# A change to a kernel

A Trainium2 kernel in Tile. Each change is traced through the code before it is run; then its result is given, and at the end why.

## The inputs

From the reference program:

~~~python
D_MODEL = 1024
BATCH = 1
SEQ = 1024
DEPTH = 1
N_HEADS = 8
N_KV_HEADS = 2
HEAD_DIM = 64
Q_WIDTH = N_HEADS * HEAD_DIM
KV_WIDTH = N_KV_HEADS * HEAD_DIM
ROPE_THETA = 500000.0
ROT_FRACTION = 4
IDX_HEADS = 8
IDX_DIM = 64
IDXQ_WIDTH = IDX_HEADS * IDX_DIM
TOPK_MAX = 256
Q_BLOCK = 128
CONV_DIM = 512
CONV_WIDTH = 3
N_BRANCHES = 2
IN_SPLIT_SIZES = (Q_WIDTH, KV_WIDTH, KV_WIDTH, IDXQ_WIDTH, IDX_DIM, IDX_HEADS,
                  CONV_DIM, CONV_DIM, CONV_DIM, N_BRANCHES * D_MODEL)
IN_WIDTH = Q_WIDTH + 2 * KV_WIDTH + IDXQ_WIDTH + IDX_DIM + IDX_HEADS + 3 * CONV_DIM + N_BRANCHES * D_MODEL
N_GROUPS = 4
EXPERTS_PER_GROUP = 8
N_EXPERTS = N_GROUPS * EXPERTS_PER_GROUP
EXPERT_TOPK = 2
D_EXPERT = 512
EXPERT_BLOCK = 128
LN_EPS = 1e-5
DEEPNORM_ALPHA = (2 * DEPTH) ** 0.25
DEEPNORM_BETA = (8 * DEPTH) ** -0.25
kernel_name = "hybrid_dsa_shortconv_hmoe_block"
_drawn_inputs = setup_inputs
def setup_inputs(seed: int = 0) -> dict:
    key = jax.random.key(seed)
    ks = jax.random.split(key, 20)
    nrm = jax.random.normal
    L = DEPTH
    v_lo = Q_WIDTH + KV_WIDTH
    v_hi = v_lo + KV_WIDTH
    w_in = nrm(ks[1], (L, D_MODEL, IN_WIDTH), jnp.float32) * D_MODEL ** -0.5
    w_in = w_in.at[:, :, v_lo:v_hi].multiply(DEEPNORM_BETA)
    return {
        "x": nrm(ks[0], (BATCH, SEQ, D_MODEL), jnp.float32),
        "w_in": w_in,
        "gate_bias": 0.01 * nrm(ks[2], (L, N_BRANCHES * D_MODEL), jnp.float32),
        "w_attn_up": nrm(ks[3], (L, Q_WIDTH, D_MODEL), jnp.float32) * Q_WIDTH ** -0.5 * DEEPNORM_BETA,
        "w_conv_up": nrm(ks[4], (L, CONV_DIM, D_MODEL), jnp.float32) * CONV_DIM ** -0.5 * DEEPNORM_BETA,
        "conv_w": nrm(ks[5], (L, CONV_WIDTH, CONV_DIM), jnp.float32) * CONV_WIDTH ** -0.5,
        "w_out": nrm(ks[6], (L, D_MODEL, D_MODEL), jnp.float32) * D_MODEL ** -0.5 * DEEPNORM_BETA,
        "ln1_g": 1.0 + 0.02 * nrm(ks[7], (L, D_MODEL), jnp.float32),
        "ln1_b": 0.02 * nrm(ks[8], (L, D_MODEL), jnp.float32),
        "router_group_w": nrm(ks[9], (L, D_MODEL, N_GROUPS), jnp.float32) * D_MODEL ** -0.5,
        "router_group_b": 0.01 * nrm(ks[10], (L, N_GROUPS), jnp.float32),
        "router_expert_w": nrm(ks[11], (L, N_GROUPS, D_MODEL, EXPERTS_PER_GROUP), jnp.float32) * D_MODEL ** -0.5,
        "router_expert_b": 0.01 * nrm(ks[12], (L, N_GROUPS, EXPERTS_PER_GROUP), jnp.float32),
        "w_gate_e": nrm(ks[13], (L, N_EXPERTS, D_MODEL, D_EXPERT), jnp.float32) * D_MODEL ** -0.5,
        "w_up_e": nrm(ks[14], (L, N_EXPERTS, D_MODEL, D_EXPERT), jnp.float32) * D_MODEL ** -0.5,
        "w_down_e": nrm(ks[15], (L, N_EXPERTS, D_EXPERT, D_MODEL), jnp.float32) * D_EXPERT ** -0.5 * DEEPNORM_BETA,
        "ln2_g": 1.0 + 0.02 * nrm(ks[16], (L, D_MODEL), jnp.float32),
        "ln2_b": 0.02 * nrm(ks[17], (L, D_MODEL), jnp.float32),
    }
def setup_inputs(seed=0):
    import zlib
    import numpy as np
    out = dict(_drawn_inputs(seed))
    spreads = {}
    factors = {'gate_bias': 41.528,
     'w_attn_up': 3.267,
     'router_group_b': 8.0,
     'router_expert_b': 21.19,
     'ln2_g': 8.152,
     'ln2_b': 8.206}
    for name, (base, spread) in spreads.items():
        noise = np.random.default_rng([zlib.crc32(name.encode()), seed]).standard_normal(out[name].shape)
        drawn = base * np.exp(spread * noise) if base else spread * noise
        out[name] = __import__('jax').numpy.asarray(drawn.astype(out[name].dtype))
    for name, factor in factors.items():
        out[name] = (out[name] * factor).astype(out[name].dtype)
    return out
~~~

## The kernel

This version passes the check below. Parts that the changes do not touch are left out, as marked.

~~~python
import math
from contextlib import ExitStack, contextmanager
import numpy as np
import concourse.bass as bass
import concourse.tile as tile
from concourse import mybir
F32 = mybir.dt.float32
F32R = mybir.dt.float32r
I16 = mybir.dt.int16
U16 = mybir.dt.uint16
I32 = mybir.dt.int32
AF = mybir.ActivationFunctionType
OP = mybir.AluOpType
AX = mybir.AxisListType
P = 128
S = 1024
D = 1024
KT = D // P
NB = S // P
NH = 8
HD = 64
NE = 32
DE = 512
TOPK = 256
LN_EPS = 1e-5
ALPHA = 2.0 ** 0.25
NEG = -1.0e30
NOVF = 15
QUOTA = {"w": 5, "c": 8, "a": 3, "g": 3}
LATE = 20000
AHEAD = 2
BATCH = 6
SPARE = (5, 6, 11, 16, 21, 26)
SPAGES = 8
PREFETCH = 6
FINE = 10
ORDER = (2, 3, 6, 7, 0, 1, 4, 5)
EARLY_OUT = 5
OUT_STEP = 2
SIG = 2
ATH = 1
OHB = 8
LO0 = 2
ATAG = "c"
OUT_AT = 3
NT = 3
LAST = 4
DVE_NORM = (7,)
POOL_NORM = ()
FAST = ()
FINISH = {8: (5, 7), 9: (6,), 10: ()}
YTAG = {29: "aa", 30: "ac", 31: "cw"}
MINFILL = 400.
MINFILL0 = 800.
FILLEND = 32
ET = mybir.EngineType
class PageList:
    def __init__(self, pages):
        self.pages = pages
    def __getitem__(self, key):
        return self.pages[key[1] // 2][:, key[1] % 2]
def build(tc, I, out):
    nc = tc.nc
    es = ExitStack()
    PSUM = bass.MemoryType.PSUM
    const = es.enter_context(tc.tile_pool(name="const", bufs=1))
    dram = es.enter_context(tc.tile_pool(name="dram", bufs=1, space=bass.MemoryType.DRAM))
    ot_d = dram.tile([P, 4, S], F32, name="ot_d")
    qn_d = dram.tile([S, 512], F32, name="qn_d")
    ga_d = dram.tile([8, P, S], F32, name="ga_d")
    gc_d = dram.tile([8, P, S], F32, name="gc_d")
    h1_d = dram.tile([S, D], F32, name="h1_d")
    y_d = dram.tile([S, D], F32, name="y_d")
    def iota(shape, pattern, base, mult, name, pool=None):
        t = (pool or const).tile(shape, F32, name=name)
        nc.gpsimd.iota(t, pattern=pattern, base=base, channel_multiplier=mult,
                       allow_small_or_imprecise_dtypes=True)
        return t
    diff = iota([P, P], [[1, P]], 0, -1, "diff")
    ident = const.tile([P, P], F32, name="ident")
    nc.vector.tensor_scalar(ident, diff, 0.0, None, op0=OP.is_equal)
    identr = const.tile([P, P], F32R, name="identr")
    nc.vector.tensor_copy(identr, ident)
    bias01 = const.tile([P, 2 * P], F32, name="bias01")
    nc.vector.memset(bias01, 0.0)
    nc.vector.tensor_scalar(bias01[:, P:], diff, 0.0, NEG, op0=OP.is_gt, op1=OP.mult)
    wis = const.tile([P, NB, 8], F32, name="wis")
    big = es.enter_context(tc.tile_pool(name="big", bufs=4))
    pg = es.enter_context(tc.tile_pool(name="pg", bufs=1))
    def page(name, shape=(P, 1024), dt=F32, tag="w"):
        return pg.tile(list(shape), dt, name=name, tag=tag, bufs=QUOTA[tag])
    def prio(offset):
        @contextmanager
        def g():
            tc.cur_priority += offset
            yield
            tc.cur_priority -= offset
        return g()
    def chunk(name, shape, dt=F32R):
        return big.tile(list(shape), dt, name=name, tag="er")
    def part(name, shape, tag, bufs, dt=F32, pool=None):
        return (pool or kv).tile(list(shape), dt, name=name, tag=tag, bufs=bufs)
    exps = {}
    def split(src, hi, lo, hi_eng="act", lo_eng="dve"):
        if hi_eng == "act":
            exps["last"] = nc.scalar.activation(hi, src, AF.Copy).ins
        else:
            nc.vector.tensor_copy(hi, src)
        eng = nc.vector if lo_eng == "dve" else nc.gpsimd
        eng.tensor_tensor(lo, src, hi.bitcast(F32), op=OP.subtract)
    def load_split(src, r, h, l, lo_eng="dve"):
        nc.sync.dma_start(r, src)
        split(r, h, l, lo_eng=lo_eng)
    def mm3(ps, sh, sl, mh, ml, start, stop):
        nc.tensor.matmul(ps, sh, mh, start=start, stop=False)
        nc.tensor.matmul(ps, sh, ml, start=False, stop=False)
        return nc.tensor.matmul(ps, sl, mh, start=False, stop=stop).ins
    dp = ExitStack()
    ps = dp.enter_context(tc.tile_pool(name="ps", bufs=2, space=PSUM))
    def psf(name, shape=(P, 512), tag="f", dt=F32):
        return ps.tile(list(shape), dt, name=name, tag=tag, bufs={"f": 2, "l": 3, "tr": 2, "pv": 1}[tag])
    d0 = ExitStack()
    kv = d0.enter_context(tc.tile_pool(name="kv", bufs=1))
    def load_pair(name, i, cols, tag, w, rtag="w"):
        r = page("wr", [P, 2, cols], tag=rtag)
        h = page("wh", [P, 2, cols], F32R, tag)
        l = page("wl", [P, 2, cols], F32R, tag)
        load_split(I[name][:, 2 * i:2 * i + 2], r, h, l)
        w[0].extend((h[:, 0], h[:, 1]))
        w[1].extend((l[:, 0], l[:, 1]))
# ... lines 131 to 143 left out
    cosb = const.tile([P, NB, 16], F32, name="cosb")
    nc.sync.dma_start(cosb, I["rope"][0])
    sinb = const.tile([P, NB, 16], F32, name="sinb")
    nc.sync.dma_start(sinb, I["rope"][1])
    gbias = const.tile([P, 16], F32, name="gbias")
    nc.sync.dma_start(gbias, I["gate_bias"])
    cw = const.tile([P, 4, 3], F32, name="cw")
    nc.sync.dma_start(cw, I["conv_w"])
    kT = kv.tile([P, 3, S], F32R, name="kT")
    kiT = [page("kiT", dt=F32R, tag="g") for _ in range(2)]
    vhl = kv.tile([P, NB, 2, P], F32R, name="vhl")
    def load_nat(name, cols, tags):
        w = [], []
        for i in range(4):
            load_pair(name, i, cols, tags[i], w, "wg"[i % 2])
        return w
    def proj_nat(w, cols, t):
        p = psf("pj")
        for k in range(KT):
            mm3(p[:, :cols], xh[k][:, t * P:(t + 1) * P], xl[k][:, t * P:(t + 1) * P], w[0][k], w[1][k],
                k == 0, k == KT - 1)
        return p
    def rope(n, t, heads):
        c = cosb[:, t, :][:, None, :].to_broadcast([P, heads, 16])
        s0 = sinb[:, t, 0:8][:, None, :].to_broadcast([P, heads, 8])
        s1 = sinb[:, t, 8:16][:, None, :].to_broadcast([P, heads, 8])
        a = kv.tile([P, 8, 16], F32, name="ropea", tag="ropea", bufs=1)
        b = kv.tile([P, 8, 16], F32, name="ropeb", tag="ropeb", bufs=1)
        a, b = a[:, :heads], b[:, :heads]
        nc.gpsimd.tensor_tensor(b[:, :, 0:8], n[:, :, 8:16], s0, op=OP.mult)
        nc.gpsimd.tensor_tensor(b[:, :, 8:16], n[:, :, 0:8], s1, op=OP.mult)
        nc.gpsimd.tensor_tensor(a, n[:, :, 0:16], c, op=OP.mult)
        nc.gpsimd.tensor_tensor(n[:, :, 0:16], a, b, op=OP.add)
    def stack(n, flip=0):
        st = page("st", [P, NH, 2, HD], F32R, "a")
        n3 = n.rearrange("p (h d) -> p h d", h=NH)
        for a, h0, h1 in ((0, 0, NH - flip), (1, NH - flip, NH)):
            if h1 > h0:
                nc.vector.tensor_copy(st[:, h0:h1, a], n3[:, h0:h1])
                nc.gpsimd.tensor_tensor(st[:, h0:h1, 1 - a], n3[:, h0:h1], st[:, h0:h1, a].bitcast(F32),
                                        op=OP.subtract)
        return st
    def stack_T(st, qT, half):
        tr = psf("tr", (P, 4, P), "tr", F32R)
        for h in range(4):
            nc.tensor.transpose(tr[:, h], st[:, 4 * half + h].rearrange("p a d -> p (a d)"), identr)
        nc.scalar.activation(qT[:, 4 * half:4 * half + 4], tr, AF.Copy)
# ... lines 191 to 204 left out
        st = page("kst", [P, 5, P], F32R, "a")
# ... lines 206 to 212 left out
        tr = psf("tr", (P, 4, P), "tr", F32R)
# ... lines 214 to 217 left out
        tr = psf("tr", (P, 4, P), "tr", F32R)
# ... lines 219 to 222 left out
    for t in range(2, NB):
# ... lines 224 to 227 left out
        st = stack(qn)
        qT = page("qiT", [P, NH, P], F32R, "a")
        for half in range(2):
            stack_T(st, qT, half)
        L = (t + 1) * P
        sc = kv.tile([P, L], F32, name=f"score{t}")
# ... lines 234 to 255 left out
    junk = kv.tile([P, S], U16, name="junk")
    keys = kv.tile([P, 18 * P], U16, name="keys")
    def topk(blocks):
        ng = len(blocks)
        V = nc.vector
        def tmp(name, dt=F32):
            return const.tile([P, ng], dt, name=f"{name}{blocks[0]}")
        cnt, acc, neg, sg, off, need = [tmp(n) for n in ("cnt", "acc", "neg", "sg", "off", "need")]
        hi, lo, msk = [tmp(n, I32) for n in ("thi", "tlo", "msk")]
        L = [(t + 1) * P for t in blocks]
        key = [keys[:, sum(L[:i]):sum(L[:i + 1])] for i in range(ng)]
        def count(op, dt, c, o):
            for i in range(ng):
                V.tensor_scalar(junk[:, :L[i]], key[i].bitcast(dt), c[:, i:i + 1], None, op0=op, op1=OP.add,
                                accum_out=o[:, i:i + 1])
        def descend(name, base, dt, above=None):
            c = tmp(name)
            V.memset(c, base + 32768.0)
            for bit in range(15, -1, -1):
                count(OP.is_ge, dt, c, cnt)
                if above is not None:
                    V.tensor_tensor(cnt, cnt, above, op=OP.add)
                step = float(1 << bit)
                V.tensor_scalar(acc, cnt, TOPK - 0.5, step, op0=OP.is_ge, op1=OP.mult)
                V.scalar_tensor_tensor(c, acc, -step / 2 if bit else -1.0, c, op0=OP.add, op1=OP.add)
            return c
# ... lines 282 to 287 left out
        above = tmp("above")
        count(OP.is_gt, I16, th, above)
        V.tensor_scalar(neg, th, 0.0, None, op0=OP.is_lt)
        V.tensor_scalar(sg, neg, -2.0, 1.0, op0=OP.mult, op1=OP.add)
        V.tensor_scalar(off, neg, 65535.0, None, op0=OP.mult)
# ... lines 293 to 299 left out
        V.tensor_scalar(msk, neg, 32767.0, None, op0=OP.mult)
        V.tensor_tensor(hi, hi, msk, op=OP.bitwise_xor)
        V.tensor_scalar(hi, hi, 16, None, op0=OP.logical_shift_left)
        V.tensor_tensor(tl, tl, sg, op=OP.mult)
        V.tensor_tensor(lo, tl, off, op=OP.add)
        V.tensor_tensor(hi, hi, lo, op=OP.bitwise_or)
        for i, t in enumerate(blocks):
            s = score[t]
            T = hi.bitcast(F32)[:, i:i + 1]
# ... lines 309 to 316 left out
    def load_col(j, rtag="a"):
        r = page("cr", [P, KT, P], tag=rtag)
        h = page("ch", [P, KT, P], F32R)
        l = page("cl", [P, KT, P], F32R)
        load_split(I["w_ct"][j], r, h, l, "pool")
        return h, l
    def proj_col(j, use):
        h, l = load_col(j)
        for n in range(2):
            c = slice(n * 512, n * 512 + 512)
            p = psf("pc")
            for k in range(KT):
                mm3(p, h[:, k], l[:, k], xh[k][:, c], xl[k][:, c], k == 0, k == KT - 1)
            use(p, c)
    def load_up(name, j, late=False):
        w = page("uw", [P, 2, 4, P], F32R)
        r = page("ur", [P, 4, P], tag="a") if late else part("ur", [P, 4, P], "u", 2)
        load_split(I[name][j], r, w[:, 0], w[:, 1], "pool")
        return w
    convh, convl = [], []
    conv_y = {}
    def conv_in(i):
        cc = page("cc", tag="g")
        proj_col(3 * i, lambda p, c: nc.scalar.activation(cc[:, c], p, AF.Copy))
        proj_col(3 * i + 1, lambda p, c: nc.vector.tensor_tensor(cc[:, c], p, cc[:, c], op=OP.mult))
        y = page("y", tag="g")
        nc.vector.tensor_scalar(y, cc, cw[:, i, 2:3], None, op0=OP.mult)
        nc.vector.scalar_tensor_tensor(y[:, 1:], cc[:, :S - 1], cw[:, i, 1:2], y[:, 1:], op0=OP.mult, op1=OP.add)
        nc.vector.scalar_tensor_tensor(y[:, 2:], cc[:, :S - 2], cw[:, i, 0:1], y[:, 2:], op0=OP.mult, op1=OP.add)
        conv_y[i] = y
    def conv_out(i):
        y = conv_y[i]
        h = page("convh", dt=F32R, tag="c")
        l = page("convl", dt=F32R, tag="c")
        def gated(p, c):
            nc.vector.tensor_tensor(y[:, c], p, y[:, c], op=OP.mult)
            split(y[:, c], h[:, c], l[:, c], lo_eng="pool")
        proj_col(3 * i + 2, gated)
        convh.append(h)
        convl.append(l)
    def up_half(uw, xh, xl, n, p):
        for k in range(4):
            yield mm3(p, uw[:, 0, k], uw[:, 1, k], xh(k), xl(k), k == 0, k == 3)
    def gconv_tile(j):
        uw = load_up("w_cu", j)
        g = page("g", tag="g")
        proj_col(12 + j, lambda p, c: nc.scalar.activation(g[:, c], p, AF.Sigmoid, bias=gbias[:, 8 + j:9 + j],
                                                           scale=1.0))
        for n in range(2):
            c = slice(n * 512, n * 512 + 512)
            p = psf("pu")
            for _ in up_half(uw, lambda k: convh[k][:, c], lambda k: convl[k][:, c], n, p):
                pass
            nc.vector.tensor_tensor(g[:, c], p, g[:, c], op=OP.mult)
        nc.sync.dma_start(gc_d[j], g)
# ... lines 372 to 386 left out
    def load_att(i, c, h, l, tag):
        load_split(ot_d[:, 2 * i:2 * i + 2, c], page("ar", [P, 2, 512], tag=tag)[:, :, :c.stop - c.start], h, l)
    def merge(n):
        for _ in range(2):
            mt.append(chunk("mt", [P, 8, 2, 256]))
        ah, al = att[n]
        c = slice(n * 512, n * 512 + 512)
        for j in range(8):
            uw = load_up("w_au", j, n == 1)
            gg = page("gg", [P, 2, 512], tag="g")
            nc.sync.dma_start(gg[:, 0], ga_d[j][:, c])
            ggs.append(nc.sync.dma_start(gg[:, 1], gc_d[j][:, c]).ins)
            p = psf("pu")
            for k, m in enumerate(up_half(uw, lambda k: ah[:, k], lambda k: al[:, k], n, p)):
                if k == SIG:
                    with tc.issue_after(exps["ph"]), tc.issue_after(exps["exp"]):
                        nc.scalar.activation(gg[:, 0], gg[:, 0], AF.Sigmoid, bias=gbias[:, j:j + 1], scale=1.0)
                if k == 3:
                    nc.vector.tensor_tensor(gg[:, 0], p, gg[:, 0], op=OP.mult)
                    nc.vector.tensor_tensor(gg[:, 1], gg[:, 0], gg[:, 1], op=OP.add)
                    for q in range(2):
                        split(gg[:, 1, q * 256:(q + 1) * 256], mt[2 * n + q][:, j, 0], mt[2 * n + q][:, j, 1])
                yield
# ... lines 410 to 417 left out
    def att_query(b):
        qn = part("aqn", [P, 512], "ah", 2)
        nc.sync.dma_start(qn, qn_d[b * P:(b + 1) * P, :])
        st = stack(qn, 4)
        qTs[b] = page("qT", [P, NH, P], F32R, "a")
        for half in range(2):
            yield 512
            stack_T(st, qTs[b], half)
    probs = {}
    def att_probs(b, hp):
        L = (b + 1) * P
# ... lines 429 to 462 left out
        def products(k0, n):
            ph, pl = halves[k0]
            for i, w in enumerate((ph, pl)):
                for kk in range(n):
                    k = k0 + kk
                    nc.tensor.matmul(o, vhl[:, k, g], w[:, kk].rearrange("p a q -> p (a q)"), start=k + i == 0,
                                     stop=k == b and i == 1)
# ... lines 470 to 502 left out
    for i in range(FILLEND):
        const_w = MINFILL if i >= 8 else MINFILL0
        if i < len(units):
            L = (units[i][0] + 1) * P
# ... lines 507 to 513 left out
    for _ in att_query(0):
        pass
    for i in range(len(units) + AHEAD):
# ... lines 517 to 527 left out
        while gens:
            for gn in list(gens):
                cost = next(gn, None)
                if cost is None:
                    gens.remove(gn)
                    continue
                if done == 1 and i >= len(units):
                    fill = merge(0)
                    done = 2
                if done == 2:
                    next(fill, None)
                    continue
                credit += ratio * (cost + (MINFILL if i >= 8 else MINFILL0))
                while credit > 0:
                    credit -= 1536
                    if next(fill, 0) == 0 and done == 0:
                        done = 1
                        a = chunk("att0", [P, 2, 4, 512])
# ... lines 546 to 549 left out
    ath = [page("ath", [P, 2, 512], F32R, "c") for _ in range(4)]
    with tc.issue_after(exps["ph"]):
        for i in range(2):
            split(ar[i][:, :, :384], ath[i][:, :, :384], ath[2 + i][:, :, :384])
# ... lines 554 to 556 left out
    for _ in fill:
        pass
    d0.close()
    ovr = es.enter_context(tc.tile_pool(name="ovr", bufs=1, side="right"))
    sp = es.enter_context(tc.tile_pool(name="sp", bufs=SPAGES, side="right"))
    dr = ExitStack()
    rt = dr.enter_context(tc.tile_pool(name="rt", bufs=1, side="right"))
    wr = rt.tile([P, KT, 36], F32, name="wr")
    nc.sync.dma_start(wr, I["w_router"])
    rb = rt.tile([P, 36], F32, name="rb")
    nc.sync.dma_start(rb, I["b_router"].to_broadcast([P, 36]))
    lgt = rt.tile([P, NB, 36], F32, name="lgt")
    ones = rt.tile([P, P], F32, name="ones")
    nc.vector.memset(ones, 1.0)
    woh, wol = {}, {}
    def spage(name, dt=F32):
        return sp.tile([P, 1024], dt, name=name, tag="p")
    def load_out(i):
        if i in (2, 3, 6, 7):
            h, l = spage("woh", F32R), spage("wol", F32R)
        else:
            h = page("woh", dt=F32R, tag="w" if i in (4, 5) else "c")
            l = page("wol", dt=F32R, tag="w" if i in (4, 5) else "c")
        load_split(I["w_out"][:, i], page("wor", tag="c"), h, l)
        woh[i], wol[i] = h, l
    def norm_params(pool, i):
        g = pool("lng")
        nc.sync.dma_start(g, I["ln"][2 * i:2 * i + 1].to_broadcast([P, D]))
        b = pool("lnb")
        nc.sync.dma_start(b, I["ln"][2 * i + 1:2 * i + 2].to_broadcast([P, D]))
        return g, b
    def layer_norm(s, st, g, b, o, sq):
        nc.vector.tensor_scalar(st[:, 1:2], st[:, 0:1], -1.0 / D, None, op0=OP.mult)
        nc.scalar.activation(sq, s, AF.Square, bias=st[:, 1:2], scale=1.0, accum_out=st[:, 2:3])
        nc.vector.tensor_scalar(st[:, 3:4], st[:, 2:3], 1.0 / D, LN_EPS, op0=OP.mult, op1=OP.add)
        nc.scalar.activation(st[:, 4:5], st[:, 3:4], AF.Sqrt)
        nc.vector.reciprocal(st[:, 5:6], st[:, 4:5])
        nc.vector.scalar_tensor_tensor(o, s, st[:, 1:2], g, op0=OP.add, op1=OP.mult)
        for c in (slice(0, D // 2), slice(D // 2, D)):
            nc.vector.scalar_tensor_tensor(o[:, c], o[:, c], st[:, 5:6], b[:, c], op0=OP.mult, op1=OP.add)
    for i, _ in enumerate(merge(1)):
        if i % 4 == OUT_STEP and 0 <= i // 4 - OUT_AT < EARLY_OUT:
            with tc.issue_after(ggs[-1]):
                load_out(ORDER[i // 4 - OUT_AT])
    for i in ORDER[EARLY_OUT:]:
        load_out(i)
    g1, b1 = norm_params(lambda n: page(n, tag="c"), 0)
    raw0 = [page("er", tag=t) for t in "wcc"] + [rt.tile([P, 1024], F32, name="er")]
    for j, r in enumerate(raw0):
        nc.sync.dma_start(r, I["w_e"][0][:, 1024 * j:1024 * (j + 1)])
    iota32 = iota([P, NE], [[1, NE]], 0, 0, "iota32")
    iota128 = iota([P, P], [[1, P]], 0, 0, "iota128")
    tokm = iota([P, NB], [[P, NB]], -2 * S, 1, "tokm")
    pcol = iota([P, 1], [[0, 1]], 0, 1, "pcol")
    upper = rt.tile([P, P], F32, name="upper")
    nc.vector.tensor_scalar(upper, diff, 0.0, None, op0=OP.is_gt)
    V = nc.vector
    gates = const.tile([P, 2, NB], F32, name="gates")
    M = [ovr.tile([P, NB, NE], F32, name=f"M{k}") for k in range(2)]
    R = [rt.tile([P, NB, 2, NE], F32, name=f"R{k}") for k in range(2)]
    msum = rt.tile([P, NB, NE], F32, name="msum")
    mpre = rt.tile([P, NB + 1, NE], F32, name="mpre")
    pos = ovr.tile([P, 2, NB], F32, name="pos")
    V.memset(mpre[:, 0], 0.0)
    early = rt.tile([P, 2 * NE], F32, name="early")
    def choose(b0, b1, inline):
        n = b1 - b0
        bs = slice(b0, b1)
        def small(name, shape):
            return rt.tile([P] + list(shape), F32, name=f"{name}{b0}")
        def first_max(vals, m, name):
            mxv = small(name + "m", [n])
            V.tensor_reduce(mxv, vals, axis=AX.X, op=OP.max)
            eq = small(name + "q", [n, m])
            V.tensor_tensor(eq, vals, mxv[:, :, None].to_broadcast([P, n, m]), op=OP.is_equal)
            V.scalar_tensor_tensor(eq, eq, -64.0, iota32[:, :m][:, None, :].to_broadcast([P, n, m]), op0=OP.mult,
                                   op1=OP.add)
            ix = small(name + "i", [n])
            V.tensor_reduce(ix, eq, axis=AX.X, op=OP.min)
            return mxv, ix
        def onehot(o, ix, m, base):
            V.scalar_tensor_tensor(o, ix[:, :, None].to_broadcast([P, n, m]), base,
                                   iota32[:, :m][:, None, :].to_broadcast([P, n, m]), op0=OP.add, op1=OP.is_equal)
            return o
# ... lines 641 to 651 left out
        v1, i1 = first_max(sel, 8, "r1")
        def odds():
            ge = small("ge", [n, 4])
            V.tensor_tensor(ge, gl, gmax[:, :, None].to_broadcast([P, n, 4]), op=OP.subtract)
            V.tensor_tensor(v1, v1, v0, op=OP.subtract)
            nc.scalar.activation(ge, ge, AF.Exp)
            nc.scalar.activation(v1, v1, AF.Exp)
            return ge
        if inline:
            ge = odds()
        for k, ix in enumerate((i0, i1)):
            V.scalar_tensor_tensor(ix, grp, 8.0, ix, op0=OP.mult, op1=OP.add)
            onehot(M[k][:, bs], ix, NE, 64.0 * 9)
        V.tensor_tensor(msum[:, bs], M[0][:, bs], M[1][:, bs], op=OP.add)
        w = n * NE
        for t in range(b0, b1):
            V.tensor_tensor(mpre[:, t + 1], mpre[:, t], msum[:, t], op=OP.add)
        def weights(ge):
            pgrp = small("pgrp", [n])
            V.tensor_reduce(pgrp, ge, axis=AX.X, op=OP.add)
            V.tensor_scalar(v0, v1, 1.0, None, op0=OP.add)
            V.tensor_tensor(v0, v0, pgrp, op=OP.mult)
            V.reciprocal(gates[:, 0, bs], v0)
            V.tensor_tensor(gates[:, 1, bs], gates[:, 0, bs], v1, op=OP.mult)
            for k in range(2):
                nc.gpsimd.tensor_tensor(R[k][:, bs, 1], M[k][:, bs],
                                        gates[:, k, bs][:, :, None].to_broadcast([P, n, NE]), op=OP.mult)
        def places():
            pp = psf("pj")
            nc.tensor.matmul(pp[:, :w], upper, msum[:, bs].rearrange("p t e -> p (t e)"), start=True, stop=False)
            nc.tensor.matmul(pp[:, :w], ones, mpre[:, bs].rearrange("p t e -> p (t e)"), start=False, stop=True)
            for k in range(2):
                nc.gpsimd.tensor_tensor(R[k][:, bs, 0], M[k][:, bs],
                                        tokm[:, bs][:, :, None].to_broadcast([P, n, NE]), op=OP.mult)
            if inline:
                weights(ge)
            tmp = small("tmp", [2, n, NE])
            for k in range(2):
                V.tensor_tensor(tmp[:, k], M[k][:, bs], pp[:, :w].rearrange("p (t e) -> p t e", t=n), op=OP.mult)
            V.tensor_reduce(pos[:, :, bs], tmp, axis=AX.X, op=OP.add)
            ohs = {}
            for t in range(b0, b1):
                for k in range(2):
                    ohs[t, k] = rt.tile([P, P], F32, name="oh", tag="oh", bufs=OHB)
                    V.tensor_scalar(ohs[t, k], iota128, pos[:, k, t:t + 1], None, op0=OP.is_equal)
            return ohs
        def collect(p, ohs):
            for i, (t, k) in enumerate(ohs):
                nc.tensor.matmul(p[:, 0:2 * NE], ohs[t, k], R[k][:, t].rearrange("p a e -> p (a e)"),
                                 start=i == 0, stop=i == len(ohs) - 1)
        return places, odds, weights, collect
    xns, h1s, mixed = {}, {}, {}
    def mix_step(t, n, k):
        cs, c = slice(t % 2 * P, t % 2 * P + P), slice(n * 512, n * 512 + 512)
        mm3(mixed[t, n], mt[t // 2][:, k, 0, cs], mt[t // 2][:, k, 1, cs], woh[k][:, c], wol[k][:, c],
            k == ORDER[0], k == ORDER[-1])
    def mix(t, between):
        xn = xns[t] = page("xn", tag="g")
        nc.sync.dma_start(xn, I["x"][t * P:(t + 1) * P, :])
        st = part("lnst", [P, 8], "lnst", 2, pool=pg)
        if t == 0:
            for n in range(2):
                for u in range(2):
                    mixed[u, n] = psf("mix", tag="f" if u and n else "l")
            for k in ORDER:
                for u in range(2):
                    for n in range(2):
                        mix_step(u, n, k)
        for n in range(2):
            c = slice(n * 512, n * 512 + 512)
            if t > 1:
                mixed[t, n] = psf("mix", tag="l")
                for k in ORDER:
                    mix_step(t, n, k)
            V.scalar_tensor_tensor(xn[:, c], xn[:, c], ALPHA, mixed.pop((t, n)), op0=OP.mult, op1=OP.add,
                                   accum_out=st[:, 6 + n:7 + n])
            if n == 0:
                between()
        V.tensor_tensor(st[:, 0:1], st[:, 6:7], st[:, 7:8], op=OP.add)
        h1 = h1s[t] = page("h1", tag="a")
        layer_norm(xn, st, g1, b1, h1, h1)
        nc.sync.dma_start(h1_d[t * P:(t + 1) * P, :], h1)
    hTs = {}
    def turn(t):
        h1, xn = h1s.pop(t), xns.pop(t)
        nc.scalar.activation(xn, h1, AF.Copy, scale=ALPHA)
        nc.sync.dma_start(y_d[t * P:(t + 1) * P, :], xn)
        hT = hTs[t] = page("h1T", [P, KT, P], tag="a")
        for half in range(2):
            tr = psf("tr", (P, 4, P), "tr")
            for k in range(4):
                kk = 4 * half + k
                nc.tensor.transpose(tr[:, k], h1[:, kk * P:(kk + 1) * P], ident)
            exps["turn"] = nc.scalar.activation(hT[:, 4 * half:4 * half + 4], tr, AF.Copy).ins
    def logits(t):
        hT = hTs.pop(t)
        p = psf("pj")
        for k in range(KT):
            nc.tensor.matmul(p[:, :36], hT[:, k], wr[:, k], start=k == 0, stop=k == KT - 1)
        V.tensor_tensor(lgt[:, t], p[:, :36], rb, op=OP.add)
    gidx = const.tile([P, NE], I32, name="gidx")
    gate = const.tile([P, NE], F32, name="gate")
    for t in range(NB):
        mix(t, lambda: turn(max(0, t - 1 - (t == 2))) if t > 1 else None)
        for u in range(0 if t == 2 else t - 1, t) if t > 1 else ():
            if u == 1 and t == 2:
                turn(1)
            logits(u)
        if t == BATCH:
            places, odds, weights, collect = choose(0, BATCH, False)
    ohs = places()
    weights(odds())
    turn(NB - 1)
    logits(NB - 1)
    pe = psf("pe", tag="pv")
    collect(pe, ohs)
    V.tensor_scalar(early[:, 0:NE], pe[:, 0:NE], 2.0 * S, None, op0=OP.add)
    V.tensor_copy(early[:, NE:2 * NE], pe[:, NE:2 * NE])
    tensor_order.close()
    d2 = ExitStack()
    def mpage(name, shape=(P, 1024), dt=F32, tag="m", bufs=5):
        return mg.tile(list(shape), dt, name=name, tag=tag, bufs=bufs)
    xg = {}
    def token_rows(i):
        xg[i] = page("xg", tag="a")
        nc.gpsimd.memset(xg[i], 0.0)
    raw, parts, xT, gu, act, hT = {}, {}, {}, {}, {}, {}
    def w_load(i, e, c, load):
        if i in SPARE:
            raw[e, c] = [spage("er") for _ in range(4)]
            for j, r in enumerate(raw[e, c]):
                load(r, c, j)
        else:
            r = big.tile([P, 4, 1024], F32, name="er", tag="er")
            raw[e, c] = [r[:, j] for j in range(4)]
            if i < len(chunks) - FINE:
                load(r, c)
            else:
                for j in range(4):
                    load(r[:, j], c, j)
    lo_tags = []
    def lo_page(j):
        if not lo_tags:
            lo_tags.extend("wwwgwwgg")
        return page("el", dt=F32R, tag=lo_tags.pop(0))
    def split_hi(e, c):
        parts[e, c] = [page("eh", dt=F32R, tag="c") for _ in range(4)], []
        for j, h in enumerate(parts[e, c][0]):
            nc.scalar.activation(h, raw[e, c][j], AF.Copy)
    def split_lo(e, c, engines):
        hi, lo = parts[e, c]
        r = raw[e, c]
        for eng in engines:
            j = len(lo)
            lo.append(lo_page(j))
            eng.tensor_tensor(lo[j], r[j], hi[j].bitcast(F32), op=OP.subtract)
        if len(lo) == 4:
            raw.pop((e, c))
    def w_split(e, c, pool=True):
        r = raw.pop((e, c))
        hi, lo = parts[e, c] = [], []
        for j in range(4):
            hi.append(page("eh", dt=F32R, tag="c"))
            lo.append(lo_page(j))
            split(r[j], hi[j], lo[j], lo_eng="pool" if pool and j == 3 else "dve")
    def gather(e, gi):
        nc.gpsimd.indirect_dma_start(out=xg[e % 3], out_offset=None, in_=h1_d,
                                     in_offset=bass.IndirectOffsetOnAxis(ap=gi, axis=0),
                                     bounds_check=S - 1, oob_is_err=False)
    def tokens_T(e):
        xT[e] = [mpage(n, [P, KT, P], F32R, "m", 5) for n in ("exh", "exl")]
        for half in range(2):
            tr = ps2.tile([P, 4, P], F32, name="etr", tag="etr")
            for k in range(4):
                kk = 4 * half + k
                nc.tensor.transpose(tr[:, k], xg[e % 3][:, kk * P:(kk + 1) * P], ident)
            split(tr, xT[e][0][:, 4 * half:4 * half + 4], xT[e][1][:, 4 * half:4 * half + 4])
    def gate_up(e, c, half):
        if half == 0:
            gu[e, c] = ps2.tile([P, DE], F32, name=f"gu{c}", tag=f"gu{c}")
        hi, lo = parts[e, c]
        for k in range(4 * half, 4 * half + 4):
            cs = slice((k % 2) * DE, (k % 2 + 1) * DE)
            mm3(gu[e, c], xT[e][0][:, k], xT[e][1][:, k], hi[k // 2][:, cs], lo[k // 2][:, cs], k == 0, k == KT - 1)
        if half == 0:
            return
        p = gu.pop((e, c))
# ... lines 839 to 841 left out
        V.tensor_tensor(act[e], p, act[e], op=OP.mult)
    def hidden_T(e):
        hT[e] = mpage("hT", [P, 2, 4, P], F32R, "m", 5)
        tr = ps2.tile([P, 4, P], F32, name="etr", tag="etr")
        for k in range(4):
            nc.tensor.transpose(tr[:, k], act[e][:, k * P:(k + 1) * P], ident)
        split(tr, hT[e][:, 0], hT[e][:, 1])
    def down(e, gt, between=None):
        py = ps2.tile([P, D], F32, name="py", tag="py", bufs=1)
        hi, lo = parts[e, 2]
        for k in range(4):
            for n in range(2):
                cs = slice(n * 512, n * 512 + 512)
                mm3(py[:, cs], hT[e][:, 0, k], hT[e][:, 1, k], hi[k][:, cs], lo[k][:, cs], k == 0, k == 3)
            if k == 1 and between is not None:
                between()
        yo = spage("yo")
        if e == NE - 1:
            keep(e, py, gt)
        nc.scalar.activation(yo, py, AF.Copy, scale=gt)
        return yo
    def scatter(yo, si):
        nc.gpsimd.indirect_dma_start(out=y_d, out_offset=bass.IndirectOffsetOnAxis(ap=si, axis=0),
                                     in_=yo, in_offset=None, bounds_check=S - 1, oob_is_err=False, compute_op=OP.add)
    late = {}
    def keep(e, yo, gt=None):
        oh = spage("loh", F32R)
        yh, yl = (page("yh", [P, 2, 512], F32R, t) for t in YTAG[e])
        V.tensor_scalar(oh, iota_s, gidxf[:, e:e + 1], None, op0=OP.is_equal)
        for n in range(2):
            c = slice(n * 512, n * 512 + 512)
            if gt is None:
                split(yo[:, c], yh[:, n], yl[:, n])
            else:
                nc.scalar.activation(yh[:, n], yo[:, c], AF.Copy, scale=gt)
                V.scalar_tensor_tensor(yl[:, n], yo[:, c], gt, yh[:, n].bitcast(F32), op0=OP.mult, op1=OP.subtract)
        late[e] = oh, yh, yl
    def load_expert(e):
        def load(r, c, j=None):
            w = I["w_e"][e][:, 4096 * c:4096 * (c + 1)].rearrange("p (j n) -> p j n", j=4)
            nc.sync.dma_start(r, w if j is None else w[:, j])
        return load
    chunks = [(0, 0)]
    for e in range(NE - 1):
        chunks += [(e, 1), (e + 1, 0), (e, 2)]
    chunks[-1:] = [(NE - 1, 1), (NE - 2, 2), (NE - 1, 2)]
    def next_load(i):
        if i < len(chunks):
            w_load(i, *chunks[i], load_expert(chunks[i][0]))
    raw[chunks[0]] = raw0
    for i in range(1, PREFETCH):
        next_load(i)
    with tc.manual_schedule(engines={ET.PE, ET.DVE, ET.Activation, ET.Pool}):
        with tc.issue_after(exps["turn"]):
            split_hi(*chunks[0])
            split_hi(*chunks[1])
        G = nc.gpsimd
        split_lo(*chunks[0], [V, V, G, G])
        token_rows(0)
        token_rows(1)
        places, odds, weights, collect = choose(BATCH, NB, True)
        ohs = places()
        pi = psf("pi", tag="l")
        collect(pi, ohs)
        split_lo(*chunks[1], [V, G])
        V.tensor_tensor(gidx, pi[:, 0:NE], early[:, 0:NE], op=OP.add)
        V.tensor_tensor(gate, pi[:, NE:2 * NE], early[:, NE:2 * NE], op=OP.add)
        token_rows(2)
        for e in range(3):
            gather(e, gidx[:, e:e + 1])
        pc = psf("pj")
        nc.tensor.matmul(pc[:, :NE], ones, mpre[:, NB], start=True, stop=True)
        cnts = ovr.tile([P, NE], F32, name="cnts")
        V.tensor_copy(cnts, pc[:, :NE])
        dr.close()
        mg = d2.enter_context(tc.tile_pool(name="mg", bufs=1, side="right"))
        ovp = d2.enter_context(tc.tile_pool(name="ovp", bufs=1, side="right"))
        dp.close()
        ps2 = d2.enter_context(tc.tile_pool(name="ps2", bufs=2, space=PSUM))
        split_lo(*chunks[1], [V, V])
        tokens_T(0)
    tensor_order = ExitStack()
    tensor_order.enter_context(tc.manual_schedule(engines={ET.PE}))
    if True:
        for i, (e, c) in enumerate(chunks):
            next_load(i + PREFETCH)
            if i + 2 < len(chunks):
                w_split(*chunks[i + 2], i + 2 < len(chunks) - LAST)
            if c == 2:
                yo = down(e, gate[:, e:e + 1], (lambda: hidden_T(NE - 1)) if e == NE - 2 else None)
                if e < NE - NT:
                    scatter(yo, gidx[:, e:e + 1])
                else:
                    if e < NE - 1:
                        keep(e, yo)
                    late[e] += yo,
                continue
            gate_up(e, c, 0)
            if c == 0 and e > 0:
                hidden_T(e - 1)
            if c == 1:
                if e == NE - NT - 1:
                    iota_s = spage("iota_s")
                    nc.gpsimd.iota(iota_s, pattern=[[1, S]], base=0, channel_multiplier=0,
                                   allow_small_or_imprecise_dtypes=True)
                    gidxf = const.tile([P, NE], F32, name="gidxf")
# ... lines 948 to 954 left out
    warm = const.tile([P, 1], F32, name="warm")
    def second_norm(rows):
        yr = [big.tile([P, 4, 1024], F32, name="yr", tag="er") for _ in range(2)]
        ys = [yr[t // 4][:, t % 4] for t in range(NB)]
        sts = [mg.tile([P, 8], F32, name="lnst", tag="lnst", bufs=NB) for t in range(NB)]
        ps_, done = {}, {}
        for t, y in enumerate(ys):
            nc.sync.dma_start(y, y_d[t * P:(t + 1) * P, :])
        def products(t, lo, hi):
            for n in range(2):
                if lo == 0:
                    ps_[t, n] = ps2.tile([P, DE], F32, name=f"gu{n}", tag=f"gu{n}")
                for i in range(lo, hi):
                    oh, yh, yl, _ = rows[i]
                    for w in (yh, yl):
                        nc.tensor.matmul(ps_[t, n], oh[:, t * P:(t + 1) * P], w[:, n], start=i == 0 and w is yh,
                                         stop=i == len(rows) - 1 and w is yl)
        def add(t, n):
            y, c = ys[t], slice(n * 512, n * 512 + 512)
            V.scalar_tensor_tensor(y[:, c], ps_[t, n], 1.0, y[:, c], op0=OP.mult, op1=OP.add,
                                   accum_out=sts[t][:, 6 + n:7 + n])
        def square(t):
            y, st, sq = ys[t], sts[t], page("sq", tag="c")
            if rows:
                V.tensor_scalar(st[:, 1:2], st[:, 6:7], st[:, 7:8], -1.0 / D, op0=OP.add, op1=OP.mult)
            else:
                nc.scalar.activation(sq, y, AF.Copy, accum_out=st[:, 0:1])
                V.tensor_scalar(st[:, 1:2], st[:, 0:1], -1.0 / D, None, op0=OP.mult)
            nc.scalar.activation(sq, y, AF.Square, bias=st[:, 1:2], scale=1.0, accum_out=st[:, 2:3])
        def root(t):
            st = sts[t]
            V.tensor_scalar(st[:, 3:4], st[:, 2:3], 1.0 / D, LN_EPS, op0=OP.mult, op1=OP.add)
            nc.scalar.activation(st[:, 4:5], st[:, 3:4], AF.Sqrt)
        def scale(t):
            y, st = ys[t], sts[t]
            V.reciprocal(st[:, 5:6], st[:, 4:5])
            if t not in DVE_NORM:
                V.tensor_tensor(st[:, 1:2], st[:, 1:2], st[:, 5:6], op=OP.mult)
                nc.scalar.activation(y, y, AF.Identity, bias=st[:, 1:2], scale=st[:, 5:6])
                if t not in FAST:
                    nc.gpsimd.tensor_tensor(y, y, g2, op=OP.mult)
                if t in POOL_NORM:
                    nc.gpsimd.tensor_tensor(y, y, b2, op=OP.add)
        def finish(t):
            y, st = ys[t], sts[t]
            if t in DVE_NORM:
                V.scalar_tensor_tensor(y, y, st[:, 1:2], g2, op0=OP.add, op1=OP.mult)
                V.scalar_tensor_tensor(y, y, st[:, 5:6], b2, op0=OP.mult, op1=OP.add)
            elif t not in POOL_NORM:
                if t in FAST:
                    V.tensor_tensor(y, y, g2, op=OP.mult)
                V.tensor_tensor(y, y, b2, op=OP.add)
            nc.sync.dma_start(out[t * P:(t + 1) * P, :], y)
# ... lines 1008 to 1028 left out
    nbx = ovr.tile([P, NE], F32, name="nbx")
    nbi = ovr.tile([P, NE], I32, name="nbi")
    V.tensor_scalar(nbi, cnts, 127.0, None, op0=OP.add)
    V.tensor_scalar(nbi, nbi, 7, None, op0=OP.arith_shift_right)
    V.tensor_scalar(nbx, nbi, -1.0, 0.0, op0=OP.add, op1=OP.max)
    oend = const.tile([P, NE], F32, name="oend")
    V.tensor_tensor_scan(oend, nbx, nbx, 0.0, op0=OP.add, op1=OP.bypass)
    obase = ovr.tile([P, NE], F32, name="obase")
    V.tensor_tensor(obase, oend, nbx, op=OP.subtract)
    ovs = const.tile([P, 2, NB], F32, name="ovs")
    ovm = ovr.tile([P, 2, NB], F32, name="ovm")
    for k in range(2):
        tmp = ovr.tile([P, NB, NE], F32, name="tmpo", tag="tmpo")
        V.tensor_tensor(tmp, M[k], obase[:, None, :].to_broadcast([P, NB, NE]), op=OP.mult)
        V.tensor_reduce(ovs[:, k], tmp, axis=AX.X, op=OP.add)
    V.scalar_tensor_tensor(ovs, ovs, 128.0, pos, op0=OP.mult, op1=OP.add)
    V.tensor_scalar(ovm, pos, 128.0, None, op0=OP.is_ge)
    V.scalar_tensor_tensor(ovs, ovs, -127.0, ovm, op0=OP.add, op1=OP.mult)
    V.tensor_scalar(ovs, ovs, -1.0, None, op0=OP.add)
    nov = const.tile([P, 1], I32, name="nov")
    V.tensor_copy(nov, oend[:, NE - 1:NE])
    it = const.tile([P, 1], F32, name="it")
    V.memset(it, 0.0)
    dg = const.tile([P, 2, NB, 2], F32, name="dg")
# ... lines 1053 to 1057 left out
    with tc.For_i(0, n_over, 1):
        ov = ovp.tile([P, 2 * NB], F32, name="ov", tag="ov")
        sc_ = ovp.tile([P, 4], F32, name="osc", tag="osc")
        V.tensor_scalar(sc_[:, 0:1], it, -128.0, None, op0=OP.mult)
        V.tensor_scalar(ov, ovs.rearrange("p k t -> p (k t)"), sc_[:, 0:1], None, op0=OP.add)
        po = ps2.tile([P, DE], F32, name="gu0", tag="gu0")
        for i in range(2 * NB):
            oh = ovp.tile([P, P], F32, name="oh2", tag="oh2", bufs=2)
# ... lines 1066 to 1068 left out
        oi = ovp.tile([P, 8], I32, name="oi", tag="oi")
        og = ovp.tile([P, 4], F32, name="og", tag="og")
        V.tensor_scalar(oi[:, 0:1], po[:, 0:1], 2.0 * S, None, op0=OP.add)
        V.tensor_copy(og[:, 0:1], po[:, 1:2])
        em = ovp.tile([P, NE], F32, name="em", tag="em")
        V.tensor_scalar(em, oend, it, None, op0=OP.is_le, op1=OP.add, accum_out=sc_[:, 1:2])
# ... lines 1075 to 1077 left out
        def load(r, c):
            nc.gpsimd.indirect_dma_start(out=r.rearrange("p j n -> p (j n)"), out_offset=None, in_=w_rows,
                                         in_offset=bass.IndirectOffsetOnAxis(ap=oi[:, 1 + c:2 + c], axis=0),
                                         bounds_check=NE * P * 3 - 1, oob_is_err=False)
# ... lines 1082 to 1098 left out
        V.tensor_scalar(it, it, 1.0, None, op0=OP.add)
# ... lines 1100 to 1105 left out
    def tiled(m):
        return c(m.reshape(-1, P, m.shape[1]).transpose(1, 0, 2))
# ... lines 1108 to 1130 left out
    ge = a["w_gate_e"][0].reshape(NE, KT, P, DE).transpose(0, 2, 1, 3).reshape(NE, P, -1)
# ... lines 1132 to 1134 left out
    half = 8
# ... lines 1136 to 1141 left out
def kernel(**inputs):
    import concourse.bacc as _bacc
    from concourse.bass_utils import run_bass_kernel_spmd as _run
    arrays = pack(inputs)
    nc = _bacc.Bacc("TRN2", target_bir_lowering=False, num_devices=1)
    I = {n: nc.dram_tensor(f"in_{n}", a.shape, mybir.dt.from_np(a.dtype), kind="ExternalInput").ap()
         for n, a in arrays.items()}
    out = nc.dram_tensor("out_h", (S, D), F32, kind="ExternalOutput").ap()
    with tile.TileContext(nc, schedule_with_timeline_sim=True) as tc:
        build(tc, I, out)
    r = _run(nc, [{f"in_{n}": a for n, a in arrays.items()}], core_ids=[0])
    return r.results[0]["out_h"].reshape(1, S, D)
~~~

## The check

Each version is built for the chip and then run in the instruction-level simulator with its race detector on. The run must end, and the outputs must be finite and agree with the reference within bounds. A version can fail by a data race, a semaphore race, a deadlock, NaN or inf, wrong values, a read of memory that it has not written, or a refusal by the build. The simulator fills memory that was never written with NaN and refuses most reads of bytes that still belong to an earlier tile. Tile gives a tile its slot at its first write; tiles of one tag take their slots in the order in which the code first writes them, while other ready work may be reordered; a deadlock over slots is found when the kernel is built.

## Change 1, to the kernel above

~~~diff
--- before.py
+++ after.py
@@ -39,6 +39,7 @@
 OUT_STEP = 2
 SIG = 2
 ATH = 1
+H1 = 3
 OHB = 8
 LO0 = 2
 ATAG = "c"
@@ -589,7 +590,7 @@
         nc.vector.tensor_scalar(st[:, 1:2], st[:, 0:1], -1.0 / D, None, op0=OP.mult)
         nc.scalar.activation(sq, s, AF.Square, bias=st[:, 1:2], scale=1.0, accum_out=st[:, 2:3])
         nc.vector.tensor_scalar(st[:, 3:4], st[:, 2:3], 1.0 / D, LN_EPS, op0=OP.mult, op1=OP.add)
-        nc.scalar.activation(st[:, 4:5], st[:, 3:4], AF.Sqrt)
+        exps["sqrt"] = nc.scalar.activation(st[:, 4:5], st[:, 3:4], AF.Sqrt).ins
         nc.vector.reciprocal(st[:, 5:6], st[:, 4:5])
         nc.vector.scalar_tensor_tensor(o, s, st[:, 1:2], g, op0=OP.add, op1=OP.mult)
         for c in (slice(0, D // 2), slice(D // 2, D)):
@@ -734,8 +735,6 @@
     hTs = {}
     def turn(t):
         h1, xn = h1s.pop(t), xns.pop(t)
-        nc.scalar.activation(xn, h1, AF.Copy, scale=ALPHA)
-        nc.sync.dma_start(y_d[t * P:(t + 1) * P, :], xn)
         hT = hTs[t] = page("h1T", [P, KT, P], tag="a")
         for half in range(2):
             tr = psf("tr", (P, 4, P), "tr")
@@ -743,6 +742,8 @@
                 kk = 4 * half + k
                 nc.tensor.transpose(tr[:, k], h1[:, kk * P:(kk + 1) * P], ident)
             exps["turn"] = nc.scalar.activation(hT[:, 4 * half:4 * half + 4], tr, AF.Copy).ins
+        nc.scalar.activation(xn, h1, AF.Copy, scale=ALPHA)
+        nc.sync.dma_start(y_d[t * P:(t + 1) * P, :], xn)
     def logits(t):
         hT = hTs.pop(t)
         p = psf("pj")
@@ -794,10 +795,12 @@
         if not lo_tags:
             lo_tags.extend("wwwgwwgg")
         return page("el", dt=F32R, tag=lo_tags.pop(0))
-    def split_hi(e, c):
-        parts[e, c] = [page("eh", dt=F32R, tag="c") for _ in range(4)], []
-        for j, h in enumerate(parts[e, c][0]):
-            nc.scalar.activation(h, raw[e, c][j], AF.Copy)
+    def split_hi(e, c, j0, j1):
+        if j0 == 0:
+            parts[e, c] = [], []
+        for j in range(j0, j1):
+            parts[e, c][0].append(page("eh", dt=F32R, tag="c"))
+            nc.scalar.activation(parts[e, c][0][j], raw[e, c][j], AF.Copy)
     def split_lo(e, c, engines):
         hi, lo = parts[e, c]
         r = raw[e, c]
@@ -892,18 +895,21 @@
     for i in range(1, PREFETCH):
         next_load(i)
     with tc.manual_schedule(engines={ET.PE, ET.DVE, ET.Activation, ET.Pool}):
+        G = nc.gpsimd
+        EA, EB, EC = [G] * 4, (0, [V, G]), [V, V]
+        with tc.issue_after(exps["sqrt"]):
+            split_hi(*chunks[1], 0, H1)
         with tc.issue_after(exps["turn"]):
-            split_hi(*chunks[0])
-            split_hi(*chunks[1])
-        G = nc.gpsimd
-        split_lo(*chunks[0], [V, V, G, G])
+            split_hi(*chunks[1], H1, 4)
+            split_hi(*chunks[0], 0, 4)
+        split_lo(*chunks[1], EA)
         token_rows(0)
         token_rows(1)
         places, odds, weights, collect = choose(BATCH, NB, True)
         ohs = places()
         pi = psf("pi", tag="l")
         collect(pi, ohs)
-        split_lo(*chunks[1], [V, G])
+        split_lo(*chunks[EB[0]], EB[1])
         V.tensor_tensor(gidx, pi[:, 0:NE], early[:, 0:NE], op=OP.add)
         V.tensor_tensor(gate, pi[:, NE:2 * NE], early[:, NE:2 * NE], op=OP.add)
         token_rows(2)
@@ -918,7 +924,8 @@
         ovp = d2.enter_context(tc.tile_pool(name="ovp", bufs=1, side="right"))
         dp.close()
         ps2 = d2.enter_context(tc.tile_pool(name="ps2", bufs=2, space=PSUM))
-        split_lo(*chunks[1], [V, V])
+        if EC:
+            split_lo(*chunks[0], EC)
         tokens_T(0)
     tensor_order = ExitStack()
     tensor_order.enter_context(tc.manual_schedule(engines={ET.PE}))
~~~

### Trace

1. The diff, in order.
- `H1 = 3` is a new constant.
- `exps["sqrt"]` records the Sqrt of `layer_norm`.
- `turn` moves the ALPHA copy into `xn`, and the `y_d` store, behind the transposes and the `hT` copies.
- `split_hi` takes a range `j0, j1` and appends its "c" pages one by one.
- The prologue computes chunk 1 hi j=0..2 after `sqrt`, then chunk 1 hi j=3 and chunk 0 hi j=0..3 after `turn`. Lo parts: chunk 1 on `[G] * 4` before `choose`, chunk 0 j=0,1 on `[V, G]` after `collect`, chunk 0 j=2,3 on `[V, V]` after `dr.close()`. The tags touched are "c" (8 slots), "w" (5) and "g" (3).

2. `exps["sqrt"]`. Who writes the key before the first read? `mix(7)` runs `layer_norm` in the loop over `NB`, so the key holds the Sqrt of t=7. `issue_after` adds an edge on ScalarE to an instruction already traced. The three hi copies need raw pages of chunk 1, which lie in `big`. The name is bound.

3. `turn`. `xn` was last read by `scalar_tensor_tensor(o, s, ...)` in `layer_norm`. The copy reads `h1` and overwrites `xn`, and the store follows it. `exps["turn"]` is now the second `hT` copy, with the ALPHA copy behind it. For t=7, `turn(NB - 1)` is called outside the manual section. Tile tracks both the read of `h1` and the write of `xn`, and the store to `y_d` is still traced before any scatter. No bytes change hands here.

4. `split_hi` and the lists. For `chunks[1]`, `j0 == 0` creates the two lists. The call with 3, 4 appends index 3, and `parts[e, c][0][j]` matches. For `chunks[0]` one call appends all four. `split_lo` takes `j = len(lo)`: chunk 1 gets 0..3 and pops `raw`, chunk 0 gets 0,1 and later 2,3. Every index is present when it is read.

5. The "w" and "g" lo pages. `lo_tags` is "wwwgwwgg". Chunk 1 takes w,w,w,g and chunk 0 takes w,w,g,g. At the end of the mixes "w" holds `woh`/`wol` of 4 and 5 (four pages) plus `raw0[0]`, which makes 5. The four weights go free after the last mix. Chunk 1 takes three, and chunk 0 j=0 takes the fourth. Chunk 0 j=1 needs the slot of `raw0[0]`, whose readers are hi j=0 and lo j=0, both issued earlier. That closes for "w". The "g" pages were `xn`; the store of `xn` 7 frees the last of them.

6. The "c" pages, 8 slots. Which tiles hold them after `load_out`?
- `woh`, `wol` for i=0 and i=1: `tag="w" if i in (4, 5) else "c"`, four pages.
- `g1`, `b1`: two pages.
- `raw0 = [page("er", tag=t) for t in "wcc"]`: `raw0[1]` and `raw0[2]`, two pages.
The sum is 8, so the pool is full. The `wor` pages are gone once their splits end.

7. Slots for the eight `eh` pages in the new order. After the last mix the four weight pages free four slots, and after `layer_norm` of t=7 `g1` and `b1` free two. Chunk 1 hi j=0..3 take four, and chunk 0 hi j=0,1 take the other two. Chunk 0 hi j=2 is the seventh and needs `raw0[1]` or `raw0[2]` to be free. Chunk 1's hi pages cannot serve, since their matmul readers are in `gate_up(0, 1, ...)`, long after. `raw0[2]` is read by hi j=2 itself and by lo j=2, so it cannot be the one. That leaves `raw0[1]`, whose last reader is lo j=1 of chunk 0.

8. Where does that lo j=1 stand? It is the `G` of `EB = (0, [V, G])`, traced after `choose(BATCH, NB, True)`, `places()` and `collect`. The section is `manual_schedule` over PE, DVE, Activation and Pool, taken here to keep each of those queues in code order. Pool then reads: four lo of chunk 1, two memsets, the `R[k][:, bs, 0]` products, the `R[k][:, bs, 1]` products of `weights(ge)`, then lo j=1 of chunk 0. The `R[..., 1]` products read `gates[:, k, bs]`, which DVE forms from `v0` and `v1`.

9. Who makes `v1` and `ge`? `if inline: ge = odds()` runs `nc.scalar.activation(ge, ge, AF.Exp)` and `nc.scalar.activation(v1, v1, AF.Exp)`. Both are on ScalarE and are traced after chunk 0 hi j=2 and j=3. The Trainium skill's page "VectorE: DVE Perf Modes" does not help with this ordering; "TensorE: Matmul & The Clock Gate" states that ScalarE's queue is strict FIFO, so nothing passes a blocked head. The cycle is:
- ACT hi j=2 of chunk 0 waits for the slot of `raw0[1]`;
- that slot waits for Pool lo j=1 of chunk 0;
- Pool lo j=1 stands behind `R[k][:, bs, 1]`;
- that product waits for `gates`, `v1` and the Exp on ACT;
- the Exp stands behind hi j=2.
Each link comes from a printed line or from the manual order.

10. Does the previous order show the same cycle? There chunk 0's hi took the four weight slots, and chunk 1's hi j=2,3 waited for `raw0[1]` and `raw0[2]`. Those were released by `split_lo(*chunks[0], [V, V, G, G])`, standing before `choose` on both queues. No Exp was needed, so that order runs through. The change puts the releasing reads behind `choose`, while the hi copies stay in front of the Exp. Some lines of `choose` are left out, but `odds`, `weights` and `places` are printed.

11. Chunk 0 hi j=3 has the same trouble further on: it needs `raw0[2]`, released by lo j=2 on DVE in `EC`, also after `choose`. Even with j=2 through, the Exp would stay blocked.

12. `dr.close()` comes before `split_lo(*chunks[0], EC)`, and `raw0[3]` is `rt.tile(...)`. Lo j=3 therefore reads a tile of a closed pool, whose space `mg` may take over. The release of a tile depends on all its accessors, so this may only delay `mg`, or may be refused. The printed lines do not settle it.

13. Operands: `G` subtracts SBUF from SBUF into SBUF, with no PSUM operand, which is legal for Pool.

14. Weighing. The slot cycle does not depend on timing, since the eight "c" slots and three queue orders fix it, and it is expected when slots are assigned at build. The read after `dr.close()` is a second, less certain fault. The forecast is a deadlock over the "c" slots. The remaining doubt is how strictly the manual section holds ScalarE's order, and whether the closed pool is refused first.

Verdict before the run: it deadlocks (chance of passing: 7 in 100).

### Result

The version deadlocked.

~~~text
DeadlockException: Deadlock detected!
Tile eh_7649 (needed by I-7650, InstActivation from kernel.py::803) is waiting for a slot of tag 'c' of pool 'pg' (bufs=8); all of that tag's slots are held by eh_7637, eh_7639, eh_7641, eh_7643, eh_7645, eh_7647, er_6759, er_6760.
Tile er_7907 (needed by I-7908, InstDMACopy from kernel.py::885) is waiting for a slot of tag 'er' (without tag= or offset=, a tile's tag is its name) of pool 'big' (bufs=4); all of that tag's slots are held by er_7621, er_7623, er_7625, er_7844.
If the tiles on a line above must be live at the same time, raise bufs= for their tag or give some of them another tag.
  line 1157, in kernel: with tile.TileContext(nc, schedule_with_timeline_sim=True) as tc:
~~~

## Trying a fix

Steps 7 to 9 and 11 found it: `eh_7649` is chunk 0 hi j=2; six `eh` pages plus `er_6759` and `er_6760`, `raw0[1]` and `raw0[2]`, fill "c". Hi j=2,3 must follow the Exp; step 12's closed-pool read moves forward too.

~~~diff
--- before.py
+++ after.py
@@ -902,5 +902,5 @@
         with tc.issue_after(exps["turn"]):
             split_hi(*chunks[1], H1, 4)
-            split_hi(*chunks[0], 0, 4)
+            split_hi(*chunks[0], 0, 2)
         split_lo(*chunks[1], EA)
         token_rows(0)
@@ -911,4 +911,5 @@
         collect(pi, ohs)
         split_lo(*chunks[EB[0]], EB[1])
+        split_hi(*chunks[0], 2, 4)
         V.tensor_tensor(gidx, pi[:, 0:NE], early[:, 0:NE], op=OP.add)
         V.tensor_tensor(gate, pi[:, NE:2 * NE], early[:, NE:2 * NE], op=OP.add)
@@ -920,4 +921,6 @@
         cnts = ovr.tile([P, NE], F32, name="cnts")
         V.tensor_copy(cnts, pc[:, :NE])
+        if EC:
+            split_lo(*chunks[0], EC)
         dr.close()
         mg = d2.enter_context(tc.tile_pool(name="mg", bufs=1, side="right"))
@@ -925,6 +928,4 @@
         dp.close()
         ps2 = d2.enter_context(tc.tile_pool(name="ps2", bufs=2, space=PSUM))
-        if EC:
-            split_lo(*chunks[0], EC)
         tokens_T(0)
     tensor_order = ExitStack()
~~~

Six early hi pages fit the six free "c" slots, so the Exp runs. Pool lo j=1 then frees `raw0[1]` for hi j=2, and DVE lo j=2 frees `raw0[2]` for hi j=3. Lo j=3 now reads `raw0[3]` before `dr.close()`, with the DVE order unchanged. Chunk 2's third "w" page now waits for chunk 1, which the matrix products use first. A hidden slot or space fault remains possible but less likely. Chance of passing: 86 in 100.

The patched version passed the check.

The patch cures the fault: the build and the check pass; the patched version was not run on a chip. It gives up the early copies of chunk 0 hi j=2,3. The cause's "must follow the Exp" is too strong: lo j=1 and j=2 before `choose` would also free the pages. The wait in "now waits for chunk 1" comes from the change, not the patch. No run tested the `EC` move alone.

## Why change 1 failed

The deciding rule is that a tile takes its slot at its first write, and a queue kept in code order lets nothing pass a first write that waits for a slot. It comes from the check's description, the manual section and the message. Before the change `split_lo(*chunks[0], [V, V, G, G])` stood ahead of `choose`, so both raw pages were released without an Exp.

On a chip. The build stops while the instructions are being ordered, so no program exists and nothing reaches a chip.

The trace in hindsight. Steps 6 to 9 decided it, and their count of the slots held. Step 8 assumed that the manual section keeps code order on ScalarE and Pool, and both results fit that. The doubt in step 14, whether the closed pool is refused first, is settled: the build reached the ordering stage. What the late read of `raw0[3]` from step 12 would do there is not settled, because the patched version makes that read before `dr.close()`. The left-out lines of `choose` were not needed; `odds`, `weights` and `places` are printed.

To carry over. When a manually ordered section moves the last reader of a pooled page past other work, count the slots of that tag and check that no queue holds a tile's first write, waiting for that slot, ahead of an instruction the moved reader depends on.
